# A change to a kernel

A Trainium2 kernel in Tile. Each change is traced through the code before it is run; then its result is given, and at the end why.

## The inputs

From the reference program:

~~~python
D_MODEL = 1024
BATCH = 1
SEQ = 128
DEPTH = 1
DEC_BATCH = 1
DEC_SEQ = 512
PAST_LEN = 128
GRID_W = 64
N_HEADS = 8
HEAD_DIM = 64
D_NA = N_HEADS * HEAD_DIM
D_POOL = 512
POOL_WINDOWS = (2, 4, 8, 16)
N_POOL_GROUPS = len(POOL_WINDOWS)
POOL_GROUP = D_POOL // N_POOL_GROUPS
WIN_H = 8
WIN_W = 16
QB_W = 16
KB_W = 2 * QB_W
NQB = GRID_W // QB_W
D_FF = 2816
CONV_W = 3
Q_BLOCK = 128
EPS = 1e-6
NEG_INF = -1e30
D_IN = D_POOL + 3 * D_NA + 2 * D_MODEL
IN_SPLITS = (D_POOL, D_POOL + D_NA, D_POOL + 2 * D_NA, D_POOL + 3 * D_NA, D_POOL + 3 * D_NA + D_MODEL)
kernel_name = "hybrid_pool_natten_dit_step"
_drawn_inputs = setup_inputs
def setup_inputs(seed: int = 0) -> dict:
    key = jax.random.key(seed)
    ks = jax.random.split(key, 24)
    def nrm(k, shape, scale):
        return jax.random.normal(k, shape, jnp.float32) * scale
    return {
        "x_prompt": nrm(ks[0], (BATCH, SEQ, D_MODEL), 1.0),
        "x_sample": nrm(ks[1], (DEC_BATCH, DEC_SEQ, D_MODEL), 1.0),
        "cache_k": nrm(ks[2], (DEC_BATCH, DEPTH, N_HEADS, PAST_LEN, HEAD_DIM), 1.0),
        "cache_v": nrm(ks[3], (DEC_BATCH, DEPTH, N_HEADS, PAST_LEN, HEAD_DIM), 1.0),
        "c": nrm(ks[4], (DEC_BATCH, D_MODEL), 1.0),
        "c_ctx": nrm(ks[5], (D_MODEL,), 1.0),
        "norm_mix_g": 1.0 + nrm(ks[6], (DEPTH, D_MODEL), 0.1),
        "norm_ffn_g": 1.0 + nrm(ks[7], (DEPTH, D_MODEL), 0.1),
        "w_mod": nrm(ks[8], (DEPTH, D_MODEL, 6 * D_MODEL), 0.5 * D_MODEL ** -0.5),
        "b_mod": nrm(ks[9], (DEPTH, 6 * D_MODEL), 0.02),
        "w_in": nrm(ks[10], (DEPTH, D_MODEL, D_IN), D_MODEL ** -0.5),
        "q_norm_g": 1.0 + nrm(ks[11], (DEPTH, HEAD_DIM), 0.1),
        "k_norm_g": 1.0 + nrm(ks[12], (DEPTH, HEAD_DIM), 0.1),
        "pool_w": nrm(ks[13], (DEPTH, N_POOL_GROUPS, POOL_GROUP, POOL_GROUP), POOL_GROUP ** -0.5),
        "pool_scale": 1.0 + nrm(ks[14], (DEPTH, D_POOL), 0.1),
        "na_rpb": nrm(ks[15], (DEPTH, N_HEADS, 2 * WIN_H - 1, 2 * WIN_W - 1), 0.1),
        "w_pool_proj": nrm(ks[16], (DEPTH, D_POOL, D_MODEL), D_POOL ** -0.5),
        "w_na_proj": nrm(ks[17], (DEPTH, D_NA, D_MODEL), D_NA ** -0.5),
        "w_o": nrm(ks[18], (DEPTH, D_MODEL, D_MODEL), D_MODEL ** -0.5),
        "w_up": nrm(ks[19], (DEPTH, D_MODEL, 2 * D_FF), D_MODEL ** -0.5),
        "ffn_conv_w": nrm(ks[20], (DEPTH, CONV_W, 2 * D_FF), CONV_W ** -0.5),
        "ffn_conv_b": nrm(ks[21], (DEPTH, 2 * D_FF), 0.02),
        "w_down": nrm(ks[22], (DEPTH, D_FF, D_MODEL), D_FF ** -0.5),
    }
def setup_inputs(seed=0):
    import zlib
    import numpy as np
    out = dict(_drawn_inputs(seed))
    spreads = {}
    factors = {'cache_k': 6.131,
     'cache_v': 4.911,
     'q_norm_g': 8.0,
     'pool_scale': 3.989,
     'na_rpb': 8.0,
     'ffn_conv_b': 8.0}
    for name, (base, spread) in spreads.items():
        noise = np.random.default_rng([zlib.crc32(name.encode()), seed]).standard_normal(out[name].shape)
        drawn = base * np.exp(spread * noise) if base else spread * noise
        out[name] = jnp.asarray(drawn.astype(out[name].dtype))
    for name, factor in factors.items():
        out[name] = (out[name] * factor).astype(out[name].dtype)
    return out
~~~

## The kernel

This version passes the check below. Parts that the changes do not touch are left out, as marked.

~~~python
from contextlib import ExitStack
import numpy as np
import concourse.bass as bass
import concourse.tile as tile
from concourse import mybir
from concourse.masks import make_identity
from concourse._compat import with_exitstack
F32 = mybir.dt.float32
F32R = mybir.dt.float32r
AF = mybir.ActivationFunctionType
ALU = mybir.AluOpType
AX = mybir.AxisListType
PSUM = bass.MemoryType.PSUM
P = 128
D = 1024
KT = 8
SEQ = 128
LAT = 512
T = SEQ + LAT
GRID_W = 64
ROWS = 8
NH = 8
DH = 64
DFF = 2816
NF = DFF // P
EPS = 1e-6
NEG = -1e30
WIN_W = 16
WINDOWS = (2, 4, 8, 16)
TC = 644
HB = 322
C_CTX, C_LAT = 1, 131
SRAW = 6
NACC = 5
GF = (2, 1)
NSB = 6
MID = 4
CUT = 256
G0 = 10
GRP = 2
V_C, V_CC = 0, 8
V_BSA, V_BCA, V_BSF, V_BCF = 16, 24, 32, 40
V_GM, V_GF = 48, 56
V_CW, V_CB = 64, 64 + 132
V_PS = V_CB + 44
V_QG, V_KG = V_PS + 4, V_PS + 5
V_BGA, V_BGF = V_PS + 6, V_PS + 14
NV = V_PS + 22
KSTART = (0, 64, 192, 256)
def tok_cols(t):
    return slice(t * P, (t + 1) * P)
@with_exitstack
def body(ctx, tc, A):
    nc = tc.nc
    MULT, ADD, SUB, MIN = ALU.mult, ALU.add, ALU.subtract, ALU.min
    def mm3(out, whi, wlo, xhi, xlo, start, stop):
        nc.tensor.matmul(out, lhsT=whi, rhs=xhi, start=start, stop=False)
        nc.tensor.matmul(out, lhsT=whi, rhs=xlo, start=False, stop=False)
        nc.tensor.matmul(out, lhsT=wlo, rhs=xhi, start=False, stop=stop)
    def pool(stack, name, bufs=1, side="left", space=bass.MemoryType.SB):
        return stack.enter_context(tc.tile_pool(name=name, bufs=bufs, space=space, reuse_waits="tile",
                                                side=side if space == bass.MemoryType.SB else None))
    def two(ap):
        return ap.rearrange("p (a b) -> p a b", a=2)
    const = pool(ctx, "const")
    wp = pool(ctx, "wp")
    ident = const.tile([P, P], F32, name="ident")
    make_identity(nc, ident)
    vec = const.tile([P, NV], F32, name="vec")
    nc.sync.dma_start(vec, A["vec"])
    sel = const.tile([P, 2], F32, name="sel")
    nc.gpsimd.dma_start(sel, A["sel"])
    eps = const.tile([P, 1], F32, name="eps")
    nc.gpsimd.memset(eps, EPS)
    bca1 = const.tile([P, 8], F32, name="bca1")
    mraw = const.tile([P, 4, 2, 8], F32, name="mraw")
    dscr = pool(ctx, "dscr", space=bass.MemoryType.DRAM)
    gscr = dscr.tile([2, 16, P], F32, name="gscr")
    xscr = dscr.tile([P, 5, D], F32, name="xscr")
    qg8 = const.tile([P, 1], F32, name="qg8")
    nc.vector.tensor_scalar(out=bca1[:, 0:8], in0=vec[:, V_BCA:V_BCA + 8], scalar1=1.0, scalar2=None, op0=ADD)
    nc.vector.tensor_scalar(out=qg8, in0=vec[:, V_QG:V_QG + 1], scalar1=DH ** -0.5, scalar2=None, op0=MULT)
    mA = const.tile([P, 2, 8, 2], F32, name="mA")
    mS = const.tile([P, 2, 8, 2], F32, name="mS")
    cz = const.tile([P, 8, 32], F32, name="cz")
    warm = const.tile([P, 1], F32, name="warm")
# ... lines 87 to 91 left out
    PS = pool(ctx, "ps", 3, space=PSUM)
    def ps_acc():
        return PS.tile([P, 512], F32, tag="acc", name="acc", bufs=NACC)
    def ps_small():
        return PS.tile([P, 512], F32, tag="sm", name="sm", bufs=8 - NACC)
    def ps_five():
        return [ps_acc() for _ in range(4)] + [ps_small() if NACC < 5 else ps_acc()]
    pinned = [3]
    def load_raw(src, tp=None):
        r = (tp or wp).tile([P, 1024], F32, tag="raw", name="raw", bufs=SRAW if tp else 3)
        dma = nc.sync.dma_start(r, src)
        if tp or pinned[0] > 0:
            tc.keep_in_program_order(dma)
            pinned[0] -= 0 if tp else 1
        return r
    def split_to(raw, hi, lo):
        nc.scalar.copy(hi, raw)
        nc.vector.tensor_tensor(out=lo, in0=raw, in1=hi.bitcast(F32), op=SUB)
    def load_w(src, own=None):
        r = load_raw(src)
        hi, lo = [(own or wp).tile([P, 1024], F32R, tag=n, name=n, bufs=1 if own else 2) for n in ("whi", "wlo")]
        split_to(r, hi, lo)
        return hi, lo
    def mod_rows(chunk, rp):
        ps = ps_small()
        for half in range(2):
            r = load_raw(A["wm"][2 * chunk + half], rp)
            for k4 in range(4):
                nc.tensor.matmul(ps[32 * k4:32 * k4 + 32, :256], lhsT=cz[:, half * 4 + k4, :],
                                 rhs=r[:, k4 * 256:(k4 + 1) * 256], start=(half == 0), stop=(half == 1))
        rows = rp.tile([P, 256], F32, tag="mrows", name="mrows", bufs=2)
        nc.scalar.copy(rows, ps[:, :256])
        return rows
    def mod_scale_shift(kt, rows):
        ps = ps_small()
        nc.tensor.matmul(ps[:, 0:2], lhsT=rows[:, :P], rhs=sel, start=True, stop=True)
        nc.tensor.matmul(ps[:, 2:4], lhsT=rows[:, P:], rhs=sel, start=True, stop=True)
        nc.vector.tensor_scalar(out=mS[:, 0, kt, :], in0=ps[:, 0:2], scalar1=vec[:, V_BSA + kt:V_BSA + kt + 1],
                                scalar2=None, op0=ADD)
        nc.vector.tensor_scalar(out=mA[:, 0, kt, :], in0=ps[:, 2:4], scalar1=bca1[:, kt:kt + 1],
                                scalar2=vec[:, V_GM + kt:V_GM + kt + 1], op0=ADD, op1=MULT)
    def load_cond(tp):
        crow = tp.tile([P, 2, D], F32, name="crow", bufs=1)
        for c in range(2):
            tc.keep_in_program_order(nc.sync.dma_start(crow[:, c, :], A["cond"][c:c + 1, :].to_broadcast([P, D])))
        tc.keep_in_program_order(nc.scalar.activation(crow, crow, AF.Silu))
        return crow
    def mod_part(part, crow, tp, bufs=2):
        for kt in range(KT):
            r = tp.tile([P, D], F32, name="mw", bufs=bufs)
            nc.sync.dma_start(r, A["wmT"][part * KT + kt])
            p = tp.tile([P, D], F32, name="mp", bufs=1)
            nc.gpsimd.tensor_tensor(out=p, in0=r, in1=crow[:, 0, :], op=MULT)
            nc.gpsimd.tensor_tensor(out=r, in0=r, in1=crow[:, 1, :], op=MULT)
            nc.scalar.activation(p, p, AF.Copy, accum_out=mraw[:, part, 0, kt:kt + 1])
            nc.scalar.activation(r, r, AF.Copy, accum_out=mraw[:, part, 1, kt:kt + 1])
            yield
        v = (V_BSF, V_BCF, V_BGA, V_BGF)[part]
        nc.vector.tensor_tensor(out=mraw[:, part], in0=mraw[:, part],
                                in1=vec[:, v:v + 8].unsqueeze(1).to_broadcast([P, 2, 8]), op=ADD)
        if part == 0:
            nc.vector.tensor_copy(mS[:, 1].rearrange("p k c -> p c k"), mraw[:, 0])
        elif part == 1:
            nc.vector.scalar_tensor_tensor(out=mA[:, 1].rearrange("p k c -> p c k"), in0=mraw[:, 1], scalar=1.0,
                                           in1=vec[:, V_GF:V_GF + 8].unsqueeze(1).to_broadcast([P, 2, 8]),
                                           op0=ADD, op1=MULT)
        else:
            ps = ps_small()
            nc.tensor.transpose(ps[:16, :P], mraw[:, part].rearrange("p c k -> p (c k)"), ident)
            g = tp.tile([16, P], F32, name="grow", bufs=1)
            nc.vector.tensor_copy(g, ps[:16, :P])
            nc.sync.dma_start(gscr[part - 2], g)
    def tok_step(ps, kt, hi, lo, wh, wl):
        for t in range(5):
            xh, xl = hi[:, kt, tok_cols(t)], lo[:, kt, tok_cols(t)]
            nc.tensor.matmul(ps[t], lhsT=xh, rhs=wh, start=(kt == 0), stop=False)
            nc.tensor.matmul(ps[t], lhsT=xh, rhs=wl, start=False, stop=False)
            nc.tensor.matmul(ps[t], lhsT=xl, rhs=wh, start=False, stop=(kt == KT - 1))
    def halves(w, kk):
        return tuple(x[:, kk * 512:(kk + 1) * 512] for x in w)
    def mt_steps(outs, whi, wlo, xhi, xlo, nk, ncol, cut=lambda x, k, c, n: x[:, k, c:c + n]):
        wh = whi.rearrange("p (k c) -> p k c", c=P)
        wl = wlo.rearrange("p (k c) -> p k c", c=P)
        for k in range(nk):
            st, sp = k == 0, k == nk - 1
            for w, x, a, b in ((wh, xhi, True, False), (wh, xlo, False, False), (wl, xhi, False, True)):
                for o, (c, n) in zip(outs, ncol):
                    nc.tensor.matmul(o[:, :n], lhsT=w[:, k], rhs=cut(x, k, c, n), start=st and a, stop=sp and b)
            yield
    def run(steps):
        for _ in steps:
            pass
    est = ExitStack()
    hp = pool(est, "hp")
    hhi = hp.tile([P, KT, T], F32R, name="hhi")
    hlo = hp.tile([P, KT, T], F32R, name="hlo")
    en = ExitStack()
    na = pool(en, "nap", 1, "right").tile([P, 4, T], F32, name="na")
    eatt = ExitStack()
    vp = pool(eatt, "vp", 1, "right")
    VV = vp.tile([P, 10, 512], F32, name="vv")
    V, VS, VX, VC = [VV[:, j, :] for j in range(4)], [VV[:, 4 + j, :] for j in range(4)], VV[:, 8, :], VV[:, 9, :]
# ... lines 194 to 198 left out
    xnT = xp.tile([P, 5, KT, P], F32, name="xnT")
# ... lines 200 to 204 left out
    def load_x(t):
        if t == 0:
            nc.sync.dma_start(xts[0], A["xc"])
        else:
            for hb in range(2):
                nc.sync.dma_start(xts[t][hb * 64:hb * 64 + 64, :], xl_blocks[2 * (t - 1) + hb])
    def load_wv():
        wr.append(load_raw(A["wtok"][len(wr)], sp))
    def split_wv():
        hi = sp.tile([P, 1024], F32R, tag="vhi", name="vhi", bufs=4)
        lo = sp.tile([P, 1024], F32R, tag="vlo", name="vlo", bufs=4)
        r = wr[len(wv)]
        tc.keep_in_program_order(nc.scalar.copy(hi, r))
        nc.gpsimd.tensor_tensor(out=lo, in0=r, in1=hi.bitcast(F32), op=SUB)
        wv.append((hi, lo))
    def normalise(t):
        xt = xts[t]
        ssq = xp.tile([P, 1], F32, tag="ssq", name="ssq", bufs=5)
        nc.scalar.activation(junk[:, t * D:(t + 1) * D], xt, AF.Square, accum_out=ssq)
        std = xp.tile([P, 1], F32, tag="std", name="std", bufs=5)
        nc.scalar.activation(std, ssq, AF.Sqrt, bias=eps, scale=1.0 / D)
        rstd = xp.tile([P, 1], F32, tag="rstd", name="rstd", bufs=5)
# ... lines 227 to 238 left out
    def make_h(kt, c0=0, c1=T):
        hf = xp.tile([P, T], F32, tag="hf", name="hf", bufs=2)
        for c, a, b in ((0, max(c0, SEQ), c1), (1, c0, min(c1, SEQ))):
            if a < b:
                nc.vector.tensor_scalar(out=hf[:, a:b].rearrange("p (t c) -> p t c", c=P),
                                        in0=xnT[:, a // P:b // P, kt, :], scalar1=mA[:, 0, kt, c:c + 1],
                                        scalar2=mS[:, 0, kt, c:c + 1], op0=MULT, op1=ADD)
        nc.scalar.copy(hhi[:, kt, c0:c1], hf[:, c0:c1])
        nc.vector.tensor_tensor(out=hlo[:, kt, c0:c1], in0=hf[:, c0:c1], in1=hhi[:, kt, c0:c1].bitcast(F32), op=SUB)
# ... lines 248 to 267 left out
    for kt in range(KT):
# ... lines 269 to 284 left out
    for t in range(5):
        dst = VX if t == 0 else V[t - 1]
        if t % 2:
            nc.vector.tensor_copy(dst, acc[t])
        else:
            nc.scalar.copy(dst, acc[t])
    nc.gpsimd.dma_start(A["new_v"].rearrange("h s d -> s h d"), VX.rearrange("p (h d) -> p h d", h=NH))
    for j, (a, b) in enumerate(((V[0], V[1]), (V[1], VC), (VC, V[2]), (V[2], V[3]))):
        nc.gpsimd.dma_start(VS[j][0:64], a[64:128])
        nc.gpsimd.dma_start(VS[j][64:128], b[0:64])
    e0.close()
    e2 = ExitStack()
    t1 = pool(e2, "t1p").tile([P, KT, T], F32, name="t1")
    qkp = pool(eatt, "qkp", 2, "right")
    e1 = ExitStack()
    zp = pool(e1, "zp", 2)
    kgb = zp.tile([P, DH], F32, name="kgb", bufs=1)
    nc.gpsimd.dma_start(kgb, A["kg"].to_broadcast([P, DH]))
    KCOL = (640, 0, 128, 384, 512)
    mods = mod_part(0, crow, zp)
    roots = []
    def qk_product(half, mid=None):
        acc = ps_five()
        for u in range(4):
            w = ahead.pop(0) if ahead else load_w(A["wtok"][4 + 4 * half + u])
            for kk in range(2):
                tok_step(acc, 2 * u + kk, hhi, hlo, *halves(w, kk))
            if u == 1 and mid:
                mid()
            next(mods, None)
        ss = zp.tile([P, 5, 8], F32, name="ss", bufs=2)
        zs = []
        for t in range(5):
            z = zp.tile([P, 512], F32, name="z", bufs=5)
            if t % 2:
                nc.vector.tensor_copy(z, acc[t])
            else:
                nc.scalar.copy(z, acc[t])
            sq = zp.tile([P, 512], F32, name="sq", bufs=1)
            nc.vector.tensor_tensor(out=sq, in0=z, in1=z, op=MULT)
            nc.vector.tensor_reduce(out=ss[:, t, :], in_=sq.rearrange("p (h d) -> p h d", h=8), op=ADD, axis=AX.X)
            zs.append(z)
        roots.append(nc.scalar.activation(ss, ss, AF.Sqrt, bias=eps, scale=1.0 / DH).ins)
        rr = zp.tile([P, 5, 8], F32, name="rr", bufs=2)
        nc.vector.reciprocal(rr, ss)
        for t in range(5):
            z3 = zs[t].rearrange("p (h d) -> p h d", h=8)
            nc.vector.tensor_tensor(out=z3, in0=z3, in1=rr[:, t, :].unsqueeze(2).to_broadcast([P, 8, DH]), op=MULT)
            if t == 0:
                nk = zp.tile([P, 4, DH], F32, name="nk", bufs=2)
                nc.gpsimd.tensor_tensor(out=nk, in0=z3[:, 4:8, :],
                                        in1=kgb.unsqueeze(1).to_broadcast([P, 4, DH]), op=MULT)
                nc.gpsimd.dma_start(A["new_k"][4 * half:4 * half + 4].rearrange("h s d -> s h d"), nk)
        return zs
    def qk_transpose(half, zs):
        qhi = qkp.tile([P, 2, T], F32R, name="qhi")
        qlo = qkp.tile([P, 2, T], F32R, name="qlo")
        khi = qkp.tile([P, 2, 768], F32R, name="khi")
        klo = qkp.tile([P, 2, 768], F32R, name="klo")
        ck = zp.tile([P, 2, P], F32, name="ck", bufs=1)
# ... lines 345 to 357 left out
    HG = ((0, 320), (320, 320))
    H2 = ((0, 320), (320, 320))
    def grid(ap):
        return ap.rearrange("p (r hb c) -> p hb r c", r=ROWS, c=8)
    def blocks(ap):
        return ap.rearrange("p (hb r c) -> p hb r c", r=ROWS, c=8)
    def to_grid_order(fn, ctx_dst, lat_dst, ps):
        fn(ctx_dst, ps[0][:, :SEQ])
        d = grid(lat_dst)
        fn(d[:, 0:3], blocks(ps[0][:, SEQ:320]))
        fn(d[:, 3:8], blocks(ps[1][:, :320]))
    def tanh_half(dst, src):
        i = nc.scalar.activation(dst, src, AF.Tanh, scale=0.5).ins
        tc.add_manual_dep(i, roots[-1].name,
                          mybir.DependencyInfo(mybir.DependencyClass.NoSync, mybir.DependencyReason.DATA),
                          reason="one table after the other")
    def gate_steps(block, dst):
        whi, wlo = load_w(A["wmt"][block])
        g = [ps_acc(), ps_acc()]
        yield from mt_steps(g, whi, wlo, hhi, hlo, KT, HG)
        to_grid_order(tanh_half, dst[:, :SEQ], dst[:, SEQ:], g)
    def pool_gates():
        for i in range(KT):
            yield from gate_steps(4 + i, t1[:, i, :])
    gates = pool_gates()
    def gate_fill(n):
        for _ in range(n):
            next(gates, None)
    za = qk_product(0)
    QK = []
    zb = qk_product(1, lambda: QK.append(qk_transpose(0, za)))
    gate_fill(G0)
    QK.append(qk_transpose(1, zb))
    run(mods)
    e1.close()
    e3 = ExitStack()
    at = pool(e3, "at", 3, "right")
    mods = mod_part(1, crow, pool(e3, "ma"), 1)
    zero = at.tile([P, P], F32, name="zero", bufs=1)
    nc.gpsimd.memset(zero, 0.0)
    CHUNKS = ((V[0], V[1], VC), (VS[0], VS[1], VS[2]), (VS[1], VS[2], VS[3]), (VC, V[2], V[3]), (VX,))
    def load_bias(pair, n):
        bias = at.tile([P, 2, 384], F32, name="bias", bufs=2)
        nc.sync.dma_start(bias, A["bias"][n, pair])
        return bias
    def att_scores(pair, n):
        qhi, qlo, khi, klo = QK[pair // 2]
        pl = pair % 2
        nk_ = 128 if n == 4 else 384
        q0, k0 = (0, 640) if n == 4 else ((1 + n) * P, KSTART[n])
        out = []
        if n < 4:
            bias = load_bias(pair, n)
        rs = at.tile([P, 2], F32, name="rs", bufs=4)
        ss = [ps_small(), ps_acc()]
        for i, (a, b) in enumerate(((qhi, khi), (qhi, klo), (qlo, khi))):
            for h in range(2):
                r = slice(h * DH, (h + 1) * DH)
                nc.tensor.matmul(ss[h][:, :nk_], lhsT=a[r, pl, q0:q0 + P], rhs=b[r, pl, k0:k0 + nk_],
                                 start=i == 0, stop=i == 2)
        for h, s in enumerate(ss):
            ns = at.tile([P, 384], F32, name="ns", bufs=NSB)
            mx = at.tile([P, 1], F32, name="mx", bufs=4)
            nc.vector.tensor_tensor_reduce(out=ns[:, :nk_], in0=s[:, :nk_], in1=zero if n == 4 else bias[:, h, :],
                                           scale=-1.0, scalar=3.0e38, op0=ADD, op1=MIN, accum_out=mx)
            nc.scalar.activation(ns[:, :nk_], ns[:, :nk_], AF.Exp, bias=mx, scale=-1.0, accum_out=rs[:, h:h + 1])
            out.append(ns)
        ri = at.tile([P, 2], F32, name="ri", bufs=4)
        nc.vector.reciprocal(ri, rs)
        for h in range(2):
            nc.vector.tensor_scalar(out=out[h][:, :nk_], in0=out[h][:, :nk_], scalar1=ri[:, h:h + 1],
                                    scalar2=None, op0=MULT)
        return out
    def att_transpose(n, probs):
        cs = CHUNKS[n]
        pts = []
        for h in range(2):
            pt = ps_small()
            for i in range(len(cs)):
                nc.tensor.transpose(pt[:, i * P:(i + 1) * P], probs[h][:, i * P:(i + 1) * P], ident)
            w = P * len(cs)
            pT = at.tile([P, 384], F32, name="pT", bufs=4)
            if h == 0:
                nc.scalar.copy(pT[:, :w], pt[:, :w])
            else:
                nc.vector.tensor_copy(pT[:, :w], pt[:, :w])
            pts.append(pT)
        return pts
    def att_values(pair, n, pts):
        cs = CHUNKS[n]
        o = ps_small()
        for i, vt in enumerate(cs):
            for h in range(2):
                hd = (2 * pair + h) * DH
                nc.tensor.matmul(o[h * DH:(h + 1) * DH, :P], lhsT=vt[:, hd:hd + DH], rhs=pts[h][:, i * P:(i + 1) * P],
                                 start=(i == 0), stop=(i == len(cs) - 1))
        if n == 4:
            nc.vector.tensor_copy(na[:, pair, 0:SEQ], o[:, :P])
        else:
            dst = na[:, pair, SEQ:].rearrange("p (r n hb c) -> p n hb r c", r=ROWS, n=4, hb=2)[:, n]
            nc.vector.tensor_copy(dst, o[:, :P].rearrange("p (hb r c) -> p hb r c", hb=2, r=ROWS))
    units = [(p, n) for p in range(4) for n in (4, 0, 1, 2, 3)]
    probs, pts = {}, {}
    for i in range(len(units) + 2):
        if i < len(units):
            probs[i] = att_scores(*units[i])
        if i % 2:
            next(mods, None)
        gate_fill(GF[0])
        if i - 1 in probs:
            pts[i - 1] = att_transpose(units[i - 1][1], probs.pop(i - 1))
        gate_fill(GF[1])
        if i - 2 in pts:
            att_values(*units[i - 2], pts.pop(i - 2))
    run(gates)
    run(mods)
    e3.close()
    eatt.close()
    e4 = ExitStack()
    pl = pool(e4, "pl", 2)
    nhi = pl.tile([P, 4, T], F32R, name="nhi", bufs=1)
    nlo = pl.tile([P, 4, T], F32R, name="nlo", bufs=1)
    ohi = pl.tile([P, 4, T], F32R, name="ohi", bufs=1)
    olo = pl.tile([P, 4, T], F32R, name="olo", bufs=1)
    def mod_parts(*args):
        for part in (2, 3):
            yield from mod_part(part, *args)
    mods = mod_parts(crow, pool(e4, "mv"))
    eg = ExitStack()
    pg = pool(eg, "pg", 2, "right")
    pw = wp.tile([P, 1024], F32, tag="raw", name="raw", bufs=3)[:, :512]
    pwh = pg.tile([P, 512], F32R, name="pwh", bufs=1)
    pwl = pg.tile([P, 512], F32R, name="pwl", bufs=1)
    nc.sync.dma_start(pw, A["pool_w"])
    def pool_group(g):
        whi, wlo = load_w(A["wmt"][g])
        ps = [ps_acc(), ps_acc()]
        run(mt_steps(ps, whi, wlo, hhi, hlo, KT, HG))
        W = 8 + SEQ + 8 + LAT + 8
        pb = pg.tile([P, W], F32, name="pb")
        for a in (0, 8 + SEQ, W - 8):
            nc.gpsimd.memset(pb[:, a:a + 8], 0.0)
        to_grid_order(nc.scalar.copy, pb[:, 8:8 + SEQ], pb[:, 16 + SEQ:W - 8], ps)
        s, lo_, hi_ = pb, 0, W
        for w in WINDOWS[:g + 1]:
            n = pg.tile([P, W], F32, name="win")
            if w == 2:
                a, b = lo_ + 1, hi_
                nc.vector.tensor_tensor(out=n[:, a:b], in0=s[:, a - 1:b - 1], in1=s[:, a:b], op=ADD)
            else:
                q = w // 4
                a, b = lo_ + q, hi_ - q
                nc.vector.tensor_tensor(out=n[:, a:b], in0=s[:, a - q:b - q], in1=s[:, a + q:b + q], op=ADD)
            s, lo_, hi_ = n, a, b
        ic = pg.tile([P, T], F32, name="ic")
        nc.gpsimd.dma_start(ic, A["invc"][g:g + 1, :].to_broadcast([P, T]))
        pd = pg.tile([P, T], F32, name="pd", bufs=1)
        dh_ = pg.tile([P, T], F32R, name="pdh")
        dl = pg.tile([P, T], F32R, name="pdl")
        for c0, c1, o in ((0, SEQ, 8), (SEQ, T, 16)):
            nc.vector.tensor_tensor(out=pd[:, c0:c1], in0=s[:, c0 + o:c1 + o], in1=ic[:, c0:c1], op=MULT)
            nc.vector.tensor_tensor(out=pd[:, c0:c1], in0=pd[:, c0:c1], in1=pb[:, c0 + o:c1 + o], op=SUB)
        split_to(pd, dh_, dl)
        return dh_, dl
    def pool_mix(g, dh_, dl):
        sl = slice(g * P, (g + 1) * P)
        sc = vec[:, V_PS + g:V_PS + g + 1]
        ps = [ps_acc(), ps_acc()]
        run(mt_steps(ps, pwh[:, sl], pwl[:, sl], dh_.unsqueeze(1), dl.unsqueeze(1), 1, H2))
        for (c, n), o in zip(H2, ps):
            oh, ol = ohi[:, g, c:c + n], olo[:, g, c:c + n]
            nc.scalar.activation(oh, o[:, :n], AF.Copy, scale=sc)
            nc.vector.scalar_tensor_tensor(out=ol, in0=o[:, :n], scalar=sc, in1=oh.bitcast(F32), op0=MULT, op1=SUB)
    def gate_na(i):
        t2 = pl.tile([P, T], F32, name="t2", bufs=5)
        run(gate_steps(12 + i, t2))
        return t2
    t2s, pend = {}, None
    for g in range(4):
        d = pool_group(g)
        t2s[g] = gate_na(g)
        if g == 0:
            split_to(pw, pwh, pwl)
        split_to(na[:, g, :], nhi[:, g, :], nlo[:, g, :])
        next(mods, None)
        if pend:
            pool_mix(*pend)
        pend = (g, *d)
    t2s[4] = gate_na(4)
    pool_mix(*pend)
    eg.close()
    en.close()
    ex = ExitStack()
    mp = pool(ex, "mp", 1, "right")
    mhi = mp.tile([P, KT, T], F32R, name="mhi")
    mlo = mp.tile([P, KT, T], F32R, name="mlo")
    def merge(i):
        whi, wlo = load_w(A["wab"][i])
        t2 = t2s.pop(i)
        b = [ps_acc(), ps_acc()]
        run(mt_steps(b, whi[:, 512:], wlo[:, 512:], nhi, nlo, 4, H2))
        a = [ps_acc(), ps_acc()]
        run(mt_steps(a, whi[:, :512], wlo[:, :512], ohi, olo, 4, H2))
        ta = t1[:, i, :]
        for ps, t in ((b, t2), (a, ta)):
            for (c, n), o in zip(H2, ps):
                nc.vector.scalar_tensor_tensor(out=t[:, c:c + n], in0=t[:, c:c + n], scalar=1.0, in1=o[:, :n],
                                               op0=ADD, op1=MULT)
        nc.gpsimd.tensor_tensor(out=ta, in0=ta, in1=t2, op=ADD)
        mh, ml = mhi[:, i, :], mlo[:, i, :]
        nc.scalar.activation(mh, ta, AF.Copy, scale=0.5)
        nc.vector.scalar_tensor_tensor(out=ml, in0=ta, scalar=0.5, in1=mh.bitcast(F32), op0=MULT, op1=SUB)
    for i in range(KT):
        merge(i)
        for _ in range(2):
            next(mods, None)
        if i + 5 < KT:
            t2s[i + 5] = gate_na(i + 5)
    e4.close()
    e2.close()
    ecp.close()
    est.close()
    bp = pool(ctx, "bp")
    b1h = bp.tile([P, KT, HB], F32R, name="b1h")
    b1l = bp.tile([P, KT, HB], F32R, name="b1l")
    b2h = bp.tile([P, 4, HB], F32R, name="b2h")
    b2l = bp.tile([P, 4, HB], F32R, name="b2l")
    eh = ExitStack()
    fp = pool(eh, "fp")
    x1 = fp.tile([P, 5, D], F32, name="x1")
    nc.sync.dma_start(x1[:, 0, :], A["xc"])
    nc.sync.dma_start(x1[:, 1:5, :], A["xl"].rearrange("(t p) d -> p t d", p=P))
    hf = fp.tile([P, KT, 2 * HB], F32, name="hf2")
    for z in (SEQ, 2 * HB - 2):
        nc.gpsimd.memset(hf[:, :, z:z + 2], 0.0)
    gab = fp.tile([P, 2, D], F32, name="gab")
    sq0 = fp.tile([P, 5], F32, name="sq0")
    sq1 = fp.tile([P, 5], F32, name="sq1")
    nc.sync.dma_start(gab, gscr[0].rearrange("(c k) p -> (c k p)", c=2).unsqueeze(0).to_broadcast([P, 2 * D]))
    e5 = ExitStack()
    wo = pool(e5, "wo", 1, "right")
    w1h = wo.tile([P, KT, 512], F32R, name="w1h")
    w1l = wo.tile([P, KT, 512], F32R, name="w1l")
    def residual(ps, t, chunk, sq):
        sl = slice(chunk * 512, (chunk + 1) * 512)
        tmp = fp.tile([P, 512], F32, name="o_t", bufs=2)
        nc.vector.tensor_tensor(out=tmp, in0=ps, in1=gab[:, 1 if t == 0 else 0, sl], op=MULT)
        if chunk == 0:
            nc.gpsimd.tensor_tensor(out=x1[:, t, sl], in0=x1[:, t, sl], in1=tmp, op=ADD)
        else:
            nc.vector.tensor_tensor(out=x1[:, t, sl], in0=x1[:, t, sl], in1=tmp, op=ADD)
        nc.scalar.activation(tmp, x1[:, t, sl], AF.Square, accum_out=sq[:, t:t + 1])
# ... lines 610 to 620 left out
    def out_product(t, mid):
        ps = ps_acc()
        for kt in range(KT):
# ... lines 624 to 631 left out
        std = fp.tile([P, 1], F32, name="std2", bufs=2)
# ... lines 633 to 635 left out
        xn = fp.tile([P, D], F32, name="xn2", bufs=2)
        nc.scalar.activation(xn, x1[:, t, :], AF.Copy, scale=std)
        return xn
    HCOL = ((0, 130), (130, 258), (258, 386), (386, 514), (514, 2 * HB))
# ... lines 640 to 662 left out
    def sums(j0, j1):
        b11, b21 = hf[:, 0:4, j0:j1], hf[:, 4:8, j0:j1]
        b12, b22 = hf[:, 0:4, HB + j0:HB + j1], hf[:, 4:8, HB + j0:HB + j1]
        nc.vector.tensor_tensor(out=b11, in0=b12, in1=b11, op=SUB)
        nc.gpsimd.tensor_tensor(out=b12, in0=b22, in1=b12, op=SUB)
        nc.vector.tensor_tensor(out=b22, in0=b22, in1=b11, op=SUB)
        nc.gpsimd.tensor_tensor(out=b21, in0=b21, in1=b22, op=SUB)
    def split_sums(j0, j1):
        for ks, c in ((slice(4, 8), HB), (slice(0, 4), 0), (slice(0, 4), HB), (slice(4, 8), 0)):
            i = TI[ks.start, c]
            split_to(hf[:, ks, c + j0:c + j1], th[:, i:i + 4, j0:j1], tl[:, i:i + 4, j0:j1])
    TI = {(4, HB): 0, (0, 0): 4, (0, HB): 8, (4, 0): 12}
    J = ((0, 64), (64, 192), (192, HB))
# ... lines 676 to 682 left out
    e6 = ExitStack()
    tp = pool(e6, "tp", 1, "right")
    th = tp.tile([P, 16, HB], F32R, name="th")
    tl = tp.tile([P, 16, HB], F32R, name="tl")
    fw = pool(e6, "fw", 1, "right")
    B11, B21, B22 = (b1h[:, 0:4], b1l[:, 0:4]), (b1h[:, 4:8], b1l[:, 4:8]), (b2h, b2l)
    T2, T1, T3, T4 = [(th[:, i:i + 4], tl[:, i:i + 4]) for i in (0, 4, 8, 12)]
    H2C = HB - 2
    AC = TC - 2
    us = {n: [fw.tile([P, TC], F32, name=f"u{n}{j}") for j in range(b)] for n, b in (("a", 2), ("g", 1))}
    for u in us["a"] + us["g"]:
        for a in (0, TC - 1):
            nc.gpsimd.memset(u[:, a:a + 1], 0.0)
    def product(ps, w, x, cs, start=False):
        (wh, wl), (xh, xl) = w, x
        for k in range(4):
            c = slice(k * P, (k + 1) * P)
            for a, b, first, last in ((wh, xh, k == 0, False), (wh, xl, False, False), (wl, xh, False, k == 3)):
                nc.tensor.matmul(ps[:, cs], lhsT=a[:, c], rhs=b[:, k, cs], start=start and first, stop=last,
                                 skip_group_check=not start)
    def halves_of(w):
        return [tuple(x[:, i * 512:(i + 1) * 512] for x in w) for i in range(2)]
    ups = {}
    def up_a(f):
        ra, rg = load_raw(A["wup"][f]), load_raw(A["wup"][NF + f])
        a11, a12, a21, a22 = ra[:, :512], ra[:, 512:], rg[:, :512], rg[:, 512:]
        hi, lo = [wp.tile([P, 1024], F32R, tag=x, name=x, bufs=2) for x in ("whi", "wlo")]
        split_to(ra, hi, lo)
        A11, A12 = halves_of((hi, lo))
        pa, pb = ps_acc(), ps_acc()
        product(pa, A11, B11, slice(0, HB), start=True)
        product(pb, A12, B21, slice(0, HB), start=True)
        p1 = fw.tile([P, HB], F32, name="p1", bufs=1)
        nc.scalar.copy(p1, pa[:, :HB])
        nc.vector.tensor_tensor(out=us["a"][f % 2][:, 1:1 + HB], in0=pb[:, :HB], in1=p1, op=ADD)
        s = fw.tile([P, 4, 512], F32, name="ws", bufs=1)
        nc.gpsimd.tensor_tensor(out=s[:, 1], in0=a21, in1=a22, op=ADD)
        nc.gpsimd.tensor_tensor(out=s[:, 0], in0=s[:, 1], in1=a11, op=SUB)
        nc.gpsimd.tensor_tensor(out=s[:, 2], in0=a11, in1=a21, op=SUB)
        nc.gpsimd.tensor_tensor(out=s[:, 3], in0=a12, in1=s[:, 0], op=SUB)
        ups[f] = pa, s, a22
    def up_w(f):
        pa, s, a22 = ups.pop(f)
        w = []
        for tp_, src, n in ((fw, s[:, 0:2].rearrange("p a b -> p (a b)"), 1024),
                            (wp, s[:, 2:4].rearrange("p a b -> p (a b)"), 1024), (fw, a22, 512)):
            e = "" if tp_ is wp else "2" if n == 1024 else "3"
            hi, lo = [tp_.tile([P, n], F32R, tag=x + e, name=x + e, bufs=2 if tp_ is wp else 1) for x in ("whi", "wlo")]
            split_to(src, hi, lo)
            w += halves_of((hi, lo)) if n == 1024 else [(hi, lo)]
        ups[f] = pa, w
    def products_b(pa, pc, w, ua, ug, j0, j1):
        S2, S1, S3, S4, A22 = w
        cs, n0, n1 = slice(j0, j1), j0, min(j1, H2C)
        c2, h1, h2 = slice(n0, n1), slice(1 + j0, 1 + j1), slice(1 + HB + n0, 1 + HB + n1)
        product(pa, S2, T2, cs)
        u2 = fw.tile([P, H2C], F32, name="u2", bufs=1)[:, c2]
        nc.scalar.copy(u2, pa[:, c2])
        product(pc, S1, T1, c2, start=True)
        p5 = fw.tile([P, H2C], F32, name="p5", bufs=1)[:, c2]
# ... lines 743 to 756 left out
    fr = pool(e6, "fr", 2, "right")
    acc = fr.tile([P, 5, D], F32, name="acc", bufs=1)
    gfb = fr.tile([P, 2, D], F32, name="gfb", bufs=1)
    nc.sync.dma_start(gfb, gscr[1].rearrange("(c k) p -> (c k p)", c=2).unsqueeze(0).to_broadcast([P, 2 * D]))
    def conv(i, u):
        w = [vec[:, V_CW + 3 * i + j:V_CW + 3 * i + j + 1] for j in range(3)]
        a = fr.tile([P, AC], F32, name="cv", bufs=3)
        nc.scalar.activation(a, u[:, 1:1 + AC], AF.Identity, scale=w[1], bias=vec[:, V_CB + i:V_CB + i + 1])
        nc.vector.scalar_tensor_tensor(out=a, in0=u[:, 0:AC], scalar=w[0], in1=a, op0=MULT, op1=ADD)
        nc.vector.scalar_tensor_tensor(out=a, in0=u[:, 2:2 + AC], scalar=w[2], in1=a, op0=MULT, op1=ADD)
        return a
    def up_b(f):
        pa, w = ups.pop(f)
        pc = ps_acc()
        ua, ug = us["a"][f % 2], us["g"][0]
        for j in ((0, 192), (192, HB)) if f == 0 else ((0, HB),):
# ... lines 773 to 776 left out
        else:
            hi = fr.tile([P, AC], F32R, name="ahi", bufs=3)
            lo = fr.tile([P, AC], F32R, name="alo", bufs=3)
        nc.scalar.activation(a, a, AF.Silu)
        (nc.vector if f == NF - 1 else nc.gpsimd).tensor_tensor(out=a, in0=a, in1=b, op=MULT)
        split_to(a, hi, lo)
        return hi, lo
    NG = NF // GRP
    GATED = NG - 2
    def down_weights(g):
        ws, gated = [], []
        last = g == NG - 1
        for j in range(GRP):
            r = load_raw(A["wdn"][g * GRP + j])
            if last:
                w = [x.rearrange("p a b -> p (a b)")[:, j * D:(j + 1) * D] for x in (b1h, b1l)]
            else:
                w = [fr.tile([P, D], F32R, name=n, bufs=2) for n in ("dhi", "dlo")]
            split_to(r, *w)
            ws.append(w)
            if last:
                r2 = wp.tile([P, D], F32, tag="raw", name="raw", bufs=3)
                nc.gpsimd.tensor_tensor(out=r2, in0=r, in1=gfb[:, 0, :], op=MULT)
                w = [wp.tile([P, D], F32R, tag=n, name=n, bufs=2) for n in ("whi", "wlo")]
                split_to(r2, *w)
                gated.append(w)
        return ws, gated
    def down_group(g, xs, ws, gated):
        last = g == NG - 1
        for t in range(5):
            c0 = 0 if t == 0 else C_LAT - 1 + (t - 1) * P
            n = CUT if last and t == 4 else 512
            for c in range(0, D, n):
                sl = slice(c, c + n)
                ps = ps_small()[:, :n]
                for j, (hi, lo) in enumerate(gated if last and t else ws):
                    xh, xl = [x[:, c0:c0 + P] for x in xs[j]]
                    nc.tensor.matmul(ps, lhsT=xh, rhs=hi[:, sl], start=(j == 0), stop=False)
                    nc.tensor.matmul(ps, lhsT=xh, rhs=lo[:, sl], start=False, stop=False)
                    nc.tensor.matmul(ps, lhsT=xl, rhs=hi[:, sl], start=False, stop=(j == GRP - 1))
                o = acc[:, t, sl]
                gate = gfb[:, 1 if t == 0 else 0, sl]
                if g == 0:
                    nc.vector.tensor_copy(o, ps)
                elif last and t == 0:
                    tmp = fr.tile([P, 512], F32, name="y_t", bufs=1)
                    nc.vector.tensor_tensor(out=tmp, in0=ps, in1=gate, op=MULT)
                    nc.vector.tensor_tensor(out=o, in0=o, in1=tmp, op=ADD)
                else:
                    nc.vector.tensor_tensor(out=o, in0=ps, in1=o, op=ADD)
                if g == GATED:
                    nc.gpsimd.tensor_tensor(out=o, in0=o, in1=gate, op=MULT)
                    xr = fr.tile([P, 512], F32, name="xr", bufs=2)
                    nc.sync.dma_start(xr, xscr[:, t, sl])
                    (nc.gpsimd if t < 2 else nc.vector).tensor_tensor(out=o, in0=o, in1=xr, op=ADD)
                if last:
                    dst = A["yc"] if t == 0 else A["yl"][(t - 1) * P:t * P, :]
                    nc.sync.dma_start(dst[:, sl], o)
    pend = []
    for f in range(NF):
        if f + 1 < NF:
            up_a(f + 1)
        nxt = up_b(f)
        if f + 1 < NF:
            up_w(f + 1)
        g = f // GRP - 1
        if f >= NF - 2:
            pend.append(nxt)
            continue
        if f % GRP == 0 and g >= 0:
            down_group(g, pend, *down_weights(g))
            pend = []
        pend.append(nxt)
    down_group(NG - 2, pend[:GRP], *down_weights(NG - 2))
    down_group(NG - 1, pend[GRP:], *down_weights(NG - 1))
    e6.close()
def _layout(inp):
    f = lambda n: np.asarray(inp[n])
    col = lambda a: a.reshape(-1, P).T
    a = {}
    a["xc"] = f("x_prompt")[0]
# ... lines 858 to 860 left out
    cols = [col(f("c")[0]), col(f("c_ctx")), col(bm[0]), col(bm[1]), col(bm[3]), col(bm[4]),
            col(f("norm_mix_g")[0]), col(f("norm_ffn_g")[0]),
            cw.reshape(3, 2 * NF, P).transpose(2, 1, 0).reshape(P, 6 * NF), col(f("ffn_conv_b")[0]),
            col(f("pool_scale")[0]),
            np.concatenate([f("q_norm_g")[0]] * 2)[:, None], np.concatenate([f("k_norm_g")[0]] * 2)[:, None],
            col(bm[2]), col(bm[5])]
    a["vec"] = np.concatenate(cols, axis=1)
# ... lines 868 to 921 left out
_OUTS = {"yc": (SEQ, D), "yl": (LAT, D), "new_k": (NH, SEQ, DH), "new_v": (NH, SEQ, DH)}
def kernel(**inputs):
# ... lines 924 to 927 left out
    for name, a in _layout(inputs).items():
        a = np.ascontiguousarray(a)
        arrays["in_" + name] = a
        aps[name] = nc.dram_tensor("in_" + name, a.shape, mybir.dt.from_np(a.dtype), kind="ExternalInput").ap()
    for name, shape in _OUTS.items():
        aps[name] = nc.dram_tensor("out_" + name, shape, F32, kind="ExternalOutput").ap()
# ... lines 934 to 938 left out
~~~

## The check

Each version is built for the chip and then run in the instruction-level simulator with its race detector on. The run must end, and the outputs must be finite and agree with the reference within bounds. A version can fail by a data race, a semaphore race, a deadlock, NaN or inf, wrong values, a read of memory that it has not written, or a refusal by the build. The simulator fills memory that was never written with NaN and refuses most reads of bytes that still belong to an earlier tile. Tile gives a tile its slot at its first write; tiles of one tag take their slots in the order in which the code first writes them, while other ready work may be reordered; a deadlock over slots is found when the kernel is built.

## Change 1, to the kernel above

~~~diff
--- before.py
+++ after.py
@@ -136,16 +136,15 @@
             tc.keep_in_program_order(nc.sync.dma_start(crow[:, c, :], A["cond"][c:c + 1, :].to_broadcast([P, D])))
         tc.keep_in_program_order(nc.scalar.activation(crow, crow, AF.Silu))
         return crow
-    def mod_part(part, crow, tp, bufs=2):
+    def mod_part(part, crow, tp):
         for kt in range(KT):
-            r = tp.tile([P, D], F32, name="mw", bufs=bufs)
+            r = tp.tile([P, D], F32, name="mw", bufs=2)
             nc.sync.dma_start(r, A["wmT"][part * KT + kt])
-            p = tp.tile([P, D], F32, name="mp", bufs=1)
-            nc.gpsimd.tensor_tensor(out=p, in0=r, in1=crow[:, 0, :], op=MULT)
-            nc.gpsimd.tensor_tensor(out=r, in0=r, in1=crow[:, 1, :], op=MULT)
-            nc.scalar.activation(p, p, AF.Copy, accum_out=mraw[:, part, 0, kt:kt + 1])
-            nc.scalar.activation(r, r, AF.Copy, accum_out=mraw[:, part, 1, kt:kt + 1])
-            yield
+            p = tp.tile([P, D], mybir.dt.bfloat16, name="mp", bufs=1)
+            for c, o in ((0, p), (1, r)):
+                nc.vector.tensor_tensor_reduce(out=o, in0=r, in1=crow[:, c, :], scale=1.0, scalar=0.0, op0=MULT,
+                                               op1=ADD, accum_out=mraw[:, part, c, kt:kt + 1])
+                yield
         v = (V_BSF, V_BCF, V_BGA, V_BGF)[part]
         nc.vector.tensor_tensor(out=mraw[:, part], in0=mraw[:, part],
                                 in1=vec[:, v:v + 8].unsqueeze(1).to_broadcast([P, 2, 8]), op=ADD)
@@ -311,7 +310,8 @@
                 tok_step(acc, 2 * u + kk, hhi, hlo, *halves(w, kk))
             if u == 1 and mid:
                 mid()
-            next(mods, None)
+            for _ in range(2):
+                next(mods, None)
         ss = zp.tile([P, 5, 8], F32, name="ss", bufs=2)
         zs = []
         for t in range(5):
@@ -392,7 +392,10 @@
     e1.close()
     e3 = ExitStack()
     at = pool(e3, "at", 3, "right")
-    mods = mod_part(1, crow, pool(e3, "ma"), 1)
+    def mod_parts(parts, *args):
+        for part in parts:
+            yield from mod_part(part, *args)
+    mods = mod_parts((1, 2), crow, pool(e3, "ma"))
     zero = at.tile([P, P], F32, name="zero", bufs=1)
     nc.gpsimd.memset(zero, 0.0)
     CHUNKS = ((V[0], V[1], VC), (VS[0], VS[1], VS[2]), (VS[1], VS[2], VS[3]), (VC, V[2], V[3]), (VX,))
@@ -424,11 +427,10 @@
             out.append(ns)
         ri = at.tile([P, 2], F32, name="ri", bufs=4)
         nc.vector.reciprocal(ri, rs)
-        for h in range(2):
-            nc.vector.tensor_scalar(out=out[h][:, :nk_], in0=out[h][:, :nk_], scalar1=ri[:, h:h + 1],
-                                    scalar2=None, op0=MULT)
-        return out
-    def att_transpose(n, probs):
+        rb = at.tile([P, 2, DH], F32, name="rb", bufs=2)
+        nc.scalar.copy(rb, ri.unsqueeze(2).to_broadcast([P, 2, DH]))
+        return out, rb
+    def att_transpose(n, probs, rb):
         cs = CHUNKS[n]
         pts = []
         for h in range(2):
@@ -442,8 +444,8 @@
             else:
                 nc.vector.tensor_copy(pT[:, :w], pt[:, :w])
             pts.append(pT)
-        return pts
-    def att_values(pair, n, pts):
+        return pts, rb
+    def att_values(pair, n, pts, rb):
         cs = CHUNKS[n]
         o = ps_small()
         for i, vt in enumerate(cs):
@@ -451,24 +453,28 @@
                 hd = (2 * pair + h) * DH
                 nc.tensor.matmul(o[h * DH:(h + 1) * DH, :P], lhsT=vt[:, hd:hd + DH], rhs=pts[h][:, i * P:(i + 1) * P],
                                  start=(i == 0), stop=(i == len(cs) - 1))
+        nc.tensor.transpose(o[:, P:2 * P], rb.rearrange("p a b -> p (a b)"), ident)
+        r = at.tile([P, P], F32, name="rt", bufs=2)
+        nc.scalar.copy(r, o[:, P:2 * P])
         if n == 4:
-            nc.vector.tensor_copy(na[:, pair, 0:SEQ], o[:, :P])
+            nc.vector.tensor_tensor(out=na[:, pair, 0:SEQ], in0=o[:, :P], in1=r, op=MULT)
         else:
             dst = na[:, pair, SEQ:].rearrange("p (r n hb c) -> p n hb r c", r=ROWS, n=4, hb=2)[:, n]
-            nc.vector.tensor_copy(dst, o[:, :P].rearrange("p (hb r c) -> p hb r c", hb=2, r=ROWS))
+            nc.vector.tensor_tensor(out=dst, in0=o[:, :P].rearrange("p (hb r c) -> p hb r c", hb=2, r=ROWS),
+                                    in1=r.rearrange("p (hb r c) -> p hb r c", hb=2, r=ROWS), op=MULT)
     units = [(p, n) for p in range(4) for n in (4, 0, 1, 2, 3)]
     probs, pts = {}, {}
     for i in range(len(units) + 2):
         if i < len(units):
             probs[i] = att_scores(*units[i])
-        if i % 2:
-            next(mods, None)
+        next(mods, None)
         gate_fill(GF[0])
         if i - 1 in probs:
-            pts[i - 1] = att_transpose(units[i - 1][1], probs.pop(i - 1))
+            pts[i - 1] = att_transpose(units[i - 1][1], *probs.pop(i - 1))
         gate_fill(GF[1])
         if i - 2 in pts:
-            att_values(*units[i - 2], pts.pop(i - 2))
+            att_values(*units[i - 2], *pts.pop(i - 2))
+        next(mods, None)
     run(gates)
     run(mods)
     e3.close()
@@ -479,10 +485,7 @@
     nlo = pl.tile([P, 4, T], F32R, name="nlo", bufs=1)
     ohi = pl.tile([P, 4, T], F32R, name="ohi", bufs=1)
     olo = pl.tile([P, 4, T], F32R, name="olo", bufs=1)
-    def mod_parts(*args):
-        for part in (2, 3):
-            yield from mod_part(part, *args)
-    mods = mod_parts(crow, pool(e4, "mv"))
+    mods = mod_part(3, crow, pool(e4, "mv"))
     eg = ExitStack()
     pg = pool(eg, "pg", 2, "right")
     pw = wp.tile([P, 1024], F32, tag="raw", name="raw", bufs=3)[:, :512]
@@ -539,7 +542,6 @@
         if g == 0:
             split_to(pw, pwh, pwl)
         split_to(na[:, g, :], nhi[:, g, :], nlo[:, g, :])
-        next(mods, None)
         if pend:
             pool_mix(*pend)
         pend = (g, *d)
@@ -573,6 +575,7 @@
             next(mods, None)
         if i + 5 < KT:
             t2s[i + 5] = gate_na(i + 5)
+    run(mods)
     e4.close()
     e2.close()
     ecp.close()
@@ -693,13 +696,14 @@
     for u in us["a"] + us["g"]:
         for a in (0, TC - 1):
             nc.gpsimd.memset(u[:, a:a + 1], 0.0)
+    upped = [None]
     def product(ps, w, x, cs, start=False):
         (wh, wl), (xh, xl) = w, x
         for k in range(4):
             c = slice(k * P, (k + 1) * P)
             for a, b, first, last in ((wh, xh, k == 0, False), (wh, xl, False, False), (wl, xh, False, k == 3)):
-                nc.tensor.matmul(ps[:, cs], lhsT=a[:, c], rhs=b[:, k, cs], start=start and first, stop=last,
-                                 skip_group_check=not start)
+                upped[0] = nc.tensor.matmul(ps[:, cs], lhsT=a[:, c], rhs=b[:, k, cs], start=start and first,
+                                            stop=last, skip_group_check=not start).ins
     def halves_of(w):
         return [tuple(x[:, i * 512:(i + 1) * 512] for x in w) for i in range(2)]
     ups = {}
@@ -782,7 +786,7 @@
         split_to(a, hi, lo)
         return hi, lo
     NG = NF // GRP
-    GATED = NG - 2
+    GATED = NG - 3
     def down_weights(g):
         ws, gated = [], []
         last = g == NG - 1
@@ -808,7 +812,7 @@
             n = CUT if last and t == 4 else 512
             for c in range(0, D, n):
                 sl = slice(c, c + n)
-                ps = ps_small()[:, :n]
+                ps = (ps_acc if g >= NG - 2 and (c // 512 + t) % 2 else ps_small)()[:, :n]
                 for j, (hi, lo) in enumerate(gated if last and t else ws):
                     xh, xl = [x[:, c0:c0 + P] for x in xs[j]]
                     nc.tensor.matmul(ps, lhsT=xh, rhs=hi[:, sl], start=(j == 0), stop=False)
@@ -818,17 +822,17 @@
                 gate = gfb[:, 1 if t == 0 else 0, sl]
                 if g == 0:
                     nc.vector.tensor_copy(o, ps)
-                elif last and t == 0:
-                    tmp = fr.tile([P, 512], F32, name="y_t", bufs=1)
+                elif g > GATED and (t == 0 or not last):
+                    tmp = fr.tile([P, 512], F32, tag="xr", name="xr", bufs=3)
                     nc.vector.tensor_tensor(out=tmp, in0=ps, in1=gate, op=MULT)
-                    nc.vector.tensor_tensor(out=o, in0=o, in1=tmp, op=ADD)
+                    nc.gpsimd.tensor_tensor(out=o, in0=o, in1=tmp, op=ADD)
                 else:
                     nc.vector.tensor_tensor(out=o, in0=ps, in1=o, op=ADD)
                 if g == GATED:
                     nc.gpsimd.tensor_tensor(out=o, in0=o, in1=gate, op=MULT)
-                    xr = fr.tile([P, 512], F32, name="xr", bufs=2)
+                    xr = fr.tile([P, 512], F32, tag="xr", name="xr", bufs=3)
                     nc.sync.dma_start(xr, xscr[:, t, sl])
-                    (nc.gpsimd if t < 2 else nc.vector).tensor_tensor(out=o, in0=o, in1=xr, op=ADD)
+                    nc.vector.tensor_tensor(out=o, in0=o, in1=xr, op=ADD)
                 if last:
                     dst = A["yc"] if t == 0 else A["yl"][(t - 1) * P:t * P, :]
                     nc.sync.dma_start(dst[:, sl], o)
@@ -847,8 +851,10 @@
             down_group(g, pend, *down_weights(g))
             pend = []
         pend.append(nxt)
-    down_group(NG - 2, pend[:GRP], *down_weights(NG - 2))
-    down_group(NG - 1, pend[GRP:], *down_weights(NG - 1))
+    w2, w1 = down_weights(NG - 2), down_weights(NG - 1)
+    with tc.issue_after(upped[0]):
+        down_group(NG - 2, pend[:GRP], *w2)
+    down_group(NG - 1, pend[GRP:], *w1)
     e6.close()
 def _layout(inp):
     f = lambda n: np.asarray(inp[n])
~~~

### Trace

**Step 1. The hunks in order.**
- `mod_part`: the four GpSimd and ScalarE operations become two `tensor_tensor_reduce` on VectorE. `mp` becomes bf16, `mw` always has 2 slots, and there are two yields per `kt`.
- `qk_product`: two `next(mods)` per `u`.
- Attention: parts 1 and 2 run in pool `ma`. `rb` replaces the scaling of the probabilities. `att_values` adds a transpose into columns P:2P of `o`, a tile `rt`, and a multiply.
- Attention loop: two `next(mods)` per trip.
- e4: part 3 alone; one `next` goes and `run(mods)` is added before `e4.close()`.
- `product`: stores the last matmul in `upped[0]`.
- `down_group`: `GATED` 9 to 8, some outputs in tag `acc`, the `y_t` tile moves into tag `xr` with 3 slots, and some adds change engine.
- Tail: both weight sets come first, and group 9 is traced under `issue_after`.

**Step 2. Is the reduction legal and right?** `out=o, in0=r, in1=crow[:, c, :], scale=1.0, scalar=0.0, op0=MULT, op1=ADD` gives the sum of r*crow from seed 0. For c=0 the output is `p`; for c=1 it overwrites `r`, after the c=0 read on the same engine. Both SBUF inputs start at partition 0. Only the discarded product is bf16: `accum_out` is `mraw`, fp32, and the Trainium skill's Vector engine page states fp32 internal compute. Whether the builder's low-precision test looks at `out` as well as at the accumulator cannot be read here; the summed value itself has an fp32 destination. This remains a small refusal risk.

**Step 3. Are all generators finished?** Part 0 has 16 yields. Two `qk_product` calls give 4*2*2 = 16 nexts, and `run(mods)` before `e1.close()` does the tail that writes `mS[:, 1]`. Parts 1 and 2 have 32 yields; 22 trips give 44 nexts, so the tail of part 2 runs at the 33rd call, the first next of i=16. It writes `gscr[0]`, the index `part - 2`. Part 3 has 16 yields; the merges give 16, and `run(mods)` finishes with `gscr[1]` before `e4.close()` and `ecp.close()`. Each gate row is written before `gab` and `gfb` read it.

**Step 4. Does the attention phase still fit?** Bytes per partition, from printed tiles, each rounded up to 32: const 3264; wp 12288+16384 = 28672; hp 40960; na 10240; vv 20480; t1 20480; qkp 2*(10240+12288) = 45056; crow 8192. That is 177344.
The `at` pool was 512+6144+128+9216+128+128+6144 = 22400 and gains `rb` 1024 and `rt` 1024, giving 24448. The `ma` pool was 8192 and becomes 8192+2048+512 = 10752, `grow` included.
The total is 212544 against about 212,800, leaving about 300 bytes. It fits on printed lines. Any tile in left-out lines 87 to 91 or 194 to 204 that still lives in this phase would count too; none is shown. In zp and mv the bf16 tile saves 2048, so those phases shrink.

**Step 5. Does `rb` with two slots deadlock?** At trip i, code order has `att_scores(i)` write rb_i before `att_values(i-2)` reads rb_{i-2}. At i=2, rb_0 and rb_1 hold both slots, so rb_2 waits for the transpose of rb_0.
That transpose needs `o` of unit 0, in tag `sm` (3 slots). The `sm` tiles written before it in the trip are ss[0] of unit 2, then two `pt` of unit 1. ss[0] is freed by `tensor_tensor_reduce` into `ns`, with 6 slots and at most 4 probabilities live across units. The transposes read unit 1's probabilities, whose exp does not touch rb_2. `o` then takes the slot ss[0] left. Its `pts` were copied in trip 1, and `pT` has 4 slots.
No link needs rb_2. A strict ScalarE order would meet a gate's weight copy behind rb_2, but the gates use tag `acc` and are not in this chain, and Tile may issue other ready work ahead of the waiting copy. No ordering pin covers these lines. At i=16 the mod tail adds one `sm` tile, freed by its VectorE copy into `grow`; the four later requests still find free slots. The last trips, i=20 and 21, write no new `rb`. No cycle is found.

**Step 6. Does the transpose damage `o`?** It writes columns 128:256 of the bank holding the accumulation. If it came between matmuls i=0 and i=1, its clear of the bank's written-bits would make a later partial sum overwrite. It is written after the loop whose last pass has `stop=(i == len(cs) - 1)`. Tile keeps queue order between two TensorE instructions on one bank, and the skill's PSUM page says matmuls complete in program order and that the clear touches bits, not data. The finished `o[:, :P]` survives. There are no row tiles here to break that: all 128 rows are used by each instruction.

**Step 7. Is the scale in the right place?** `rb[p, h, d] = ri[p, h]`, so after the transpose row h*64+d, column p holds ri[p, h], matching `o[h * DH:(h + 1) * DH, :P]`. Division by the row sum commutes with the value product. The multiply has one PSUM input and the SBUF tile `r`. ScalarE reads the same bank first, and `r` makes VectorE wait. The rearrangements of `o` and `r` are identical.

**Step 8. The gating.** NG=11, GATED=8. Inside the loop, f=18 runs group 8: `o` plus `ps`, times gate, plus `xr`. Group 9 takes `g > GATED` and adds `ps*gate`. Group 10 with t=0 does likewise; t>0 uses weights already multiplied by `gfb[:, 0, :]` and a plain add. Every contribution is gated once. The branch's `tmp` is 512 wide, and the 256-wide case (t=4 of group 10) never enters it. GpSimd sees only SBUF `o` and `tmp`. Space: y_t 2048 + xr 4096 becomes xr 6144, no change.

**Step 9. The tail.** After f=21 `pend` holds 18, 19, 20, 21. `down_weights(9)` takes two `dhi`/`dlo` pairs, freed by group 8. `down_weights(10)` overwrites `b1h`/`b1l` (2048 of 2576 elements); their last readers are products of `up_a(21)`, traced earlier, so tracked dependencies hold the write. Gated weights take two `whi`/`wlo` slots that the f=21 products release. `raw` needs r and r2 live together, out of three.
`upped[0]` is set before use. The edge sends group 9's matmuls behind an earlier up product, and nothing in that product waits for group 9: `ahi` needs slots for 18, 19 and 20 only, on printed lines, while the storage for f=21 is left out. `acc` tiles in the tail follow `pa` and `pc` in code order and free normally.

**Step 10. Weighing.** No certain fault was found. The leading risks are the build's: the margin of about 300 bytes and the bf16 product output. The riskiest new access is the transpose into `o`, closed by its place after `stop` under queue order. Next is `rb` with two slots, closed because the chain to its release never needs the new `rb`. The forecast is a pass.

Verdict before the run: it passes the check (chance of passing: 77 in 100).

### Result

The version passed the check. It also gave the right result on a Trainium2 chip.

## Why change 1 passed

A near version produced NaN or inf:

~~~text
NonfiniteError: gscr_76 has 262144 nan elements, 100%
~~~

From that version to this one:

~~~diff
--- before.py
+++ after.py
@@ -576,4 +576,5 @@
         if i + 5 < KT:
             t2s[i + 5] = gate_na(i + 5)
+    run(mods)
     e4.close()
     e2.close()
~~~

The weakest place is the finishing code of part 3. `mod_part` now yields twice per `kt`, so part 3 alone yields 16 times. The change removes the `next(mods, None)` of the pool loop, leaving two calls in each of 8 merges, 16 in all. A Python generator runs the code after its 16th yield only on a 17th call, which is the rule from the code that decides the case. That code adds the bias, transposes the row and issues `nc.sync.dma_start(gscr[part - 2], g)` with index 1. `run(mods)` before `e4.close()` makes that call.

The near version differs only by lacking this line. The write of `gscr[1]` is then never issued, while the `gfb` load still reads that row, broadcast to `[P, 2 * D]`: 128 * 2048 = 262144 elements, exactly the count in the message, all NaN because the row was never written. `gscr[0]` comes from part 2, completed in the attention loop.

The kernel before the change was safe without the line: parts 2 and 3 had 8 yields each, 16 together, against 4 + 16 = 20 calls. How the near version behaves on a chip was not run.

The trace in hindsight. The forecast was right. Step 3 decided it: it counts 16 yields and 16 merge calls and names `run(mods)` as what finishes part 3 before `gfb` reads the row, though it does not spell out that the 16th call stops short of the write. Step 5 is false in "the four later requests": in trip 16, after the first `next`, `att_transpose` takes two `sm` tiles and `att_values` one, so three. Step 4's 212544 bytes recount correctly. The pass settles its doubts about the narrow margin and the bf16 product output at the build. Step 9 rested on left-out lines for the storage of f=21 and for other readers of `b1h` and `b1l`.

To carry over. When a change alters how often a generator yields or how often it is advanced, count calls against yields: code after the last yield needs one call more, or a draining `run`.
